# A change to a kernel

A Trainium2 kernel in raw Bass for eight cores. Each change is traced through the code before it is run; then its result is given, and at the end why.

## The inputs

From the reference program:

~~~python
D_MODEL = 1024
BATCH = 8
SEQ = 2048
DEPTH = 1
GRID_W = 64
MEM_LEN = 256
NA_HEADS = 8
NA_HEAD_DIM = 64
NA_WIDTH = NA_HEADS * NA_HEAD_DIM
NA_KH_MAX = 8
NA_KW = 16
NA_QB = 16
NA_KB = 32
HG_HEADS = 4
HG_KDIM = 128
HG_VDIM = 128
HG_QK = HG_HEADS * HG_KDIM
HG_V = HG_HEADS * HG_VDIM
HG_CHUNK = 64
MEM_HEADS = 4
MEM_HEAD_DIM = 128
MEM_WIDTH = MEM_HEADS * MEM_HEAD_DIM
N_BRANCH = 3
D_FF = 4 * D_MODEL
ALPHA = (2.0 * DEPTH) ** 0.25
BETA = (8.0 * DEPTH) ** -0.25
LN_EPS = 1e-5
RMS_EPS = 1e-6
_IN_SIZES = (NA_WIDTH, NA_WIDTH, NA_WIDTH, HG_QK, HG_V, HG_V, HG_QK, HG_QK, MEM_WIDTH, N_BRANCH * D_MODEL)
_IN_COL_SCALE = (1.0, 1.0, BETA, 1.0, BETA, 1.0, 1.0, 1.0, 1.0, 1.0)
IN_COLS = sum(_IN_SIZES)
def setup_inputs(seed: int = 0) -> dict:
    key = jax.random.key(seed)
    ks = jax.random.split(key, 20)
    f32 = jnp.float32
    nrm = lambda k, shape, s: jax.random.normal(k, shape, f32) * s
    col_scale = jnp.asarray(np.concatenate([np.full(n, s, np.float32) for n, s in zip(_IN_SIZES, _IN_COL_SCALE)]))
    mem_kv_scale = jnp.concatenate([jnp.ones((MEM_WIDTH,), f32), jnp.full((MEM_WIDTH,), BETA, f32)])
    return {
        "x": nrm(ks[0], (BATCH, SEQ, D_MODEL), 1.0),
        "mem": nrm(ks[1], (BATCH, MEM_LEN, D_MODEL), 1.0),
        "ln_emb_g": 1.0 + nrm(ks[2], (D_MODEL,), 0.02),
        "ln_emb_b": nrm(ks[3], (D_MODEL,), 0.02),
        "w_in": nrm(ks[4], (DEPTH, D_MODEL, IN_COLS), D_MODEL ** -0.5) * col_scale,
        "na_rpb": nrm(ks[5], (DEPTH, NA_HEADS, 2 * NA_KH_MAX - 1, 2 * NA_KW - 1), 0.02),
        "hg_lb_logits": nrm(ks[6], (2, DEPTH + 1, HG_QK), 0.5),
        "hg_norm_g": 1.0 + nrm(ks[7], (DEPTH, HG_V), 0.02),
        "w_mem_kv": nrm(ks[8], (DEPTH, D_MODEL, 2 * MEM_WIDTH), D_MODEL ** -0.5) * mem_kv_scale,
        "w_branch_na": nrm(ks[9], (DEPTH, NA_WIDTH, D_MODEL), BETA * NA_WIDTH ** -0.5),
        "w_branch_hg": nrm(ks[10], (DEPTH, HG_V, D_MODEL), BETA * HG_V ** -0.5),
        "w_branch_mem": nrm(ks[11], (DEPTH, MEM_WIDTH, D_MODEL), BETA * MEM_WIDTH ** -0.5),
        "w_out": nrm(ks[12], (DEPTH, D_MODEL, D_MODEL), BETA * D_MODEL ** -0.5),
        "ln1_g": 1.0 + nrm(ks[13], (DEPTH, D_MODEL), 0.02),
        "ln1_b": nrm(ks[14], (DEPTH, D_MODEL), 0.02),
        "w_ff1": nrm(ks[15], (DEPTH, D_MODEL, D_FF), BETA * D_MODEL ** -0.5),
        "w_ff2": nrm(ks[16], (DEPTH, D_FF, D_MODEL), BETA * D_FF ** -0.5),
        "ln2_g": 1.0 + nrm(ks[17], (DEPTH, D_MODEL), 0.02),
        "ln2_b": nrm(ks[18], (DEPTH, D_MODEL), 0.02),
    }
~~~

## The kernel

This version passes the check below. Parts that the changes do not touch are left out, as marked.

~~~python
import numpy as np
from contextlib import ExitStack
import concourse.bass as bass
import concourse.mybir as mybir
from concourse.bass_utils import run_bass_kernel_spmd
F32 = mybir.dt.float32
BF16 = mybir.dt.bfloat16
AF = mybir.ActivationFunctionType
ALU = mybir.AluOpType
T = 2048
D = 1024
NT = 16
# ... lines 13 to 16 left out
class Arena:
    def __init__(self, big, cap_bytes):
        self.big = big
        self.cap = cap_bytes
    def at(self, off, shape, dt):
        n = 1
        for s in shape[1:]:
            n *= s
        esz = 4 if dt == F32 else 2
        assert off % 4 == 0
        assert off + n * esz <= self.cap, (off, shape, self.cap)
        ap = self.big[:, off // 2: off // 2 + n * esz // 2]
        if dt == F32:
            ap = ap.bitcast(F32)
        if len(shape) == 3:
            ap = ap.rearrange("p (a b) -> p a b", a=shape[1])
        elif len(shape) == 4:
            ap = ap.rearrange("p (a b c) -> p a b c", a=shape[1], b=shape[2])
        if shape[0] != 128:
            ap = ap[0:shape[0]]
        return ap
# ... lines 38 to 42 left out
        self.top = lo
    def alloc(self, shape, dt):
        n = 1
        for s in shape[1:]:
            n *= s
        nbytes = n * (4 if dt == F32 else 2)
        nbytes = (nbytes + 63) // 64 * 64
        off = self.top
        assert off + nbytes <= self.hi, ("arena overflow", off, nbytes, self.hi)
        self.top += nbytes
        return self.a.at(off, shape, dt)
# ... lines 54 to 61 left out
def _na_mask_tile(j, c):
    rs = lambda r: int(np.clip(r - 4, 0, 24))
    m = np.full((128, 128), NEG, np.float32)
    kc = np.arange(64)[:, None]
    qc = np.arange(64)[None, :]
    c0 = np.clip(qc - 8, 0, 48)
# ... lines 68 to 78 left out
    kc = np.arange(64)[:, None]
# ... lines 80 to 116 left out
CAP = 211968
KB = 1024
class Eng:
# ... lines 120 to 123 left out
    def wait_ge(self, sem, value):
        if value <= 0 or self.passed.get(sem.name, 0) >= value:
            return
        if self.held is not None:
            self.e.wait_ge(self.held[0], self.held[1])
        self.held = (sem, value)
        self.passed[sem.name] = value
    def go(self, ins, sem=None):
        if self.held is not None:
            ins._wait_ge(self.held[0], self.held[1])
            self.held = None
        if sem is not None:
            ins.then_inc(sem, 1)
    def dma(self, out, in_, sem):
        if self.held is not None:
            self.e.wait_ge(self.held[0], self.held[1])
            self.held = None
        self.e.dma_start(out=out, in_=in_).then_inc(sem, 16)
def build_program():
    nc = bass.Bass("TRN2", target_bir_lowering=False)
    def din(name, shape):
        return nc.dram_tensor(name, list(shape), F32, kind="ExternalInput").ap()
    x_d = din("x", [T, D])
    mem_d = din("mem", [256, D])
    lnp_d = din("lnp", [6, D])
# ... lines 149 to 156 stand in the diff
    w_ff1_d = din("w_ff1", [D, 4096])
    w_ff2_d = din("w_ff2", [4096, D])
    ident_d = din("ident", [128, 128])
    hgm_d = din("hgm", [2, 128, 128])
    nab_d = din("nab", [8, 128, 896])
    nam_d = din("nam", [128, 2688])
    lbl_d = din("lbl", [128, 16])
    hgn_d = din("hgn", [128, 4])
    lnpT_d = din("lnpT", [128, 48])
    y_d = nc.dram_tensor("y", [T, D], F32, kind="ExternalOutput").ap()
    with ExitStack() as stack:
        big = stack.enter_context(nc.sbuf_tensor("big", [128, CAP // 2], BF16))
        pp = [stack.enter_context(nc.psum_tensor(f"pp{i}", [128, 1024], F32)) for i in range(4)]
        A = Arena(big, CAP)
        pe, act, dve, pool, sp = Eng(nc.tensor), Eng(nc.scalar), Eng(nc.vector), Eng(nc.gpsimd), Eng(nc.sync)
        def bank(k):
            return pp[k // 2][:, (k % 2) * 512:(k % 2) * 512 + 512]
        def sem(name):
            return stack.enter_context(nc.semaphore(name))
        def wsrc(ap):
            return ap.rearrange("(c p) n -> p c n", p=128)
        cb = Bump(A, 0, 12 * KB)
        ident = cb.alloc([128, 128], F32)
# ... lines 180 to 185 left out
        identb = cb.alloc([128, 128], BF16)
# ... lines 187 to 189 left out
        rec_s = [cb.alloc([128, 8], F32) for _ in range(4)]
# ... lines 191 to 195 left out
        RA, RB, RC, RD, TOP = 20 * KB, 52 * KB, 100 * KB, 132 * KB, CAP
        x0T = A.at(RA, [128, 8, T], BF16)
# ... lines 198 to 202 left out
        y_memT = A.at(RB + 32 * KB, [128, 4, T], BF16)
        ph = Bump(A, RC, TOP)
        wbuf = [ph.alloc([128, 8, 640], BF16) for _ in range(2)]
        ph_mark = ph.top
# ... lines 207 to 220 left out
        HGQ, HGF, HGB, HGO = 0, 1, 2, 3
        hp = Bump(A, RC, TOP)
# ... lines 223 to 233 left out
        hx = Bump(A, RB + 32 * KB, RB + 48 * KB)
        Sbf = [hx.alloc([128, 32, 128], BF16) for _ in range(2)]
        hy = Bump(A, 12 * KB, 20 * KB)
        Rr = [hy.alloc([128, 8, 128], F32) for _ in range(2)]
        hz = Bump(A, cb.top, 12 * KB)
        At = [hz.alloc([128, 2, 2, 128], BF16) for _ in range(2)]
        on = hz.alloc([128, 4, 128], F32)
        Xh = hp.alloc([128, 1024], F32)
        eT = [[hp.alloc([128, 32], F32) for _ in range(2)] for _ in range(2)]
# ... lines 243 to 256 stand in the diff
        sg = [p3.alloc([128, 512], F32) for _ in range(2)]
        macc = [p3.alloc([128, 512], F32) for _ in range(2)]
        tmpm = [p3.alloc([128, 512], F32) for _ in range(2)]
        wmg, wmb = [None, None], [None, None]
        for k in (1, 0):
            wmg[k] = p3.alloc([128, 8, 384], BF16)
            wmb[k] = p3.alloc([128, 4, 384], BF16)
        x1 = [A.at((179 + 4 * i if i < 7 else 171 + 4 * (i - 7) if i < 9 else 151 + 4 * (i - 9) if i < 14
                    else 92 + 4 * (i - 14)) * KB, [128, D], F32) for i in range(NT)]
# ... lines 266 to 276 left out
        d_const, d_gb = sem("d_const"), sem("d_gb")
        g_eps, v_lb, a_lb, v_om = sem("g_eps"), sem("v_lb"), sem("a_lb"), sem("v_om")
        d_x0 = [sem(f"d_x0_{i}") for i in range(NX)]
        d_id, v_g0, v_x0 = sem("d_id"), sem("v_g0"), sem("v_x0")
        v_st0, v_ag0, a_sq0, v_rc0, v_nm0 = (sem(n) for n in ("v_st0", "v_ag0", "a_sq0", "v_rc0", "v_nm0"))
        a_ln0, p_tr0, a_x0T = sem("a_ln0"), sem("p_tr0"), sem("a_x0T")
        d_wna = [sem(f"d_wna{i}") for i in range(3)]
        d_mask, d_nab = sem("d_mask"), [sem("d_nab0"), sem("d_nab1")]
        g_ones, p_naw, a_nae, g_bias = sem("g_ones"), sem("p_naw"), sem("a_nae"), sem("g_bias")
        p_sc, v_sc, a_pT, p_av, a_av = (sem(n) for n in ("p_sc", "v_sc", "a_pT", "p_av", "a_av"))
        v_rcn, v_yst, p_yna, a_yna = (sem(n) for n in ("v_rcn", "v_yst", "p_yna", "a_yna"))
        d_whs, d_whv = [sem(f"d_whs{i}") for i in range(4)], sem("d_whv")
        g_scm, p_hgw, a_hge, g_idb = sem("g_scm"), sem("p_hgw"), sem("a_hge"), sem("g_idb")
        a_G, g_K, v_I, a_X, v_kt, a_E, v_qt, g_eT = (sem(n) for n in (
            "a_G", "g_K", "v_I", "a_X", "v_kt", "a_E", "v_qt", "g_eT"))
        g_vz, d_vb, p_T, a_T, p_kv, v_R, g_S = (sem(n) for n in ("g_vz", "d_vb", "p_T", "a_T", "p_kv", "v_R", "g_S"))
# ... lines 293 to 301 stand in the diff
        d_wo, d_g1, p_o3, v_o3 = sem("d_wo"), sem("d_g1"), sem("p_o3"), sem("v_o3")
        v_st1, v_ag1, a_sq1, v_rc1, v_g1 = (sem(n) for n in ("v_st1", "v_ag1", "a_sq1", "v_rc1", "v_g1"))
        v_x1, a_x1b, p_tr1, a_x1T = (sem(n) for n in ("v_x1", "a_x1b", "p_tr1", "a_x1T"))
        d_w1, d_w2, d_g2 = [sem("d_w1_0"), sem("d_w1_1")], [sem(f"d_w2_{i}") for i in range(3)], sem("d_g2")
        p_f, a_rl, v_h, p_y, v_y = (sem(n) for n in ("p_f", "a_rl", "v_h", "p_y", "v_y"))
        v_st2, v_ag2, a_sq2, v_rc2, v_g2 = (sem(n) for n in ("v_st2", "v_ag2", "a_sq2", "v_rc2", "v_g2"))
        v_out, d_y = sem("v_out"), sem("d_y")
# ... lines 309 to 315 left out
        for tb in range(1, 4):
# ... lines 317 to 320 left out
        na_order = [x[1:] for x in start_order if x[0] == "p"]
        def na_group(tb, r):
            return na_order.index((tb, r))
        na_heads = [(hb, h, j) for hb in range(4) for h in (2 * hb, 2 * hb + 1) for j in range(NT)]
        HV0, HV1 = 10, 6
# ... lines 326 to 333 stand in the diff
        hg_tiles = []
        for m in range(8):
            hg_tiles += [7 - m, 8 + m] if m % 2 == 0 else [7 - m, 8 + m]
        def hg_slot(i):
            b = (7 - i) // 2 if i < 8 else (i - 8) // 2
# ... lines 339 to 345 left out
        def Q(ap, qr):
            return ap[:, qr * 512:(qr + 1) * 512]
# ... lines 348 to 383 left out
        def sp_program():
            for i in range(NT):
                sp.wait_ge(v_x0, i - NX + 1)
# ... lines 387 to 395 left out
            sp.dma(namask, nam_d, d_mask)
            for h in range(8):
                sp.wait_ge(g_bias, 5 * (h - 1))
                sp.dma(nabias[h % 2], nab_d[h], d_nab[h % 2])
            for h in range(4):
                sp.wait_ge(p_kv, 16 * h)
                sp.wait_ge(a_hge, 28)
                sp.wait_ge(g_vz, 1)
# ... lines 404 to 417 stand in the diff
                    sp.wait_ge(g_m, 64)
                elif i >= 7:
                    sp.wait_ge(p_br, 84)
                if i == 9:
                    sp.dma(g1, lnp_d[2:3, :].to_broadcast([128, D]), d_g1)
                    sp.dma(b1, lnp_d[3:4, :].to_broadcast([128, D]), d_g1)
                sp.dma(x1[i], x_d[i * 128:(i + 1) * 128, :], d_x1[i])
            sp.wait_ge(v_r3, 16)
            sp.dma(g2, lnp_d[4:5, :].to_broadcast([128, D]), d_g2)
            sp.dma(b2, lnp_d[5:6, :].to_broadcast([128, D]), d_g2)
            for i in range(NT):
                sp.wait_ge(v_out, i + 1)
                sp.dma(y_d[i * 128:(i + 1) * 128, :], x1[i], d_y)
            sp.e.wait_ge(d_y, 16 * NT)
        def pool_program():
# ... lines 433 to 459 left out
            def load_w(kind, h):
                pool.wait_ge(p_hgw, hg_index(kind, h - 1, 3) + 1)
# ... lines 462 to 467 left out
            def hg_eT(h, d):
                pool.wait_ge(a_E, 2 * (2 * h + d) + 2)
                pool.wait_ge(g_S, 16 * (h - 1))
# ... lines 471 to 479 left out
            pool.go(e.memset(vblk, 0.0), g_vz)
            for qr in range(4):
                hg_K(0, 0, qr)
            hg_eT(0, 0)
            for qr in range(4):
# ... lines 485 to 491 stand in the diff
                    load_w(HGF, 1)
                    load_w(HGB, 1)
                    load_w(HGQ, 1)
                for k in range(8):
                    n = 4 if k < 7 else 3
                    for d in range(2):
                        pool.wait_ge(v_R, 62 * h + 2 * (4 * k + n - 1) + d + 1)
                        pool.wait_ge(g_eT, 2 * h + d + 1)
# ... lines 500 to 506 left out
                if h + 1 < 4:
                    load_w(HGO, h + 1)
                    if h + 2 < 4:
                        load_w(HGF, h + 2)
                    hg_eT(h + 1, 0)
# ... lines 512 to 531 stand in the diff
                if 1 <= j and j + 1 < 8:
                    pool.wait_ge(p_br, 12 * j)
                    pool.dma(wmg[(j + 1) % 2], wsrc(w_mg_d[j + 1]), d_wm[(j + 1) % 2])
                    pool.dma(wmb[(j + 1) % 2], wsrc(w_mb_d[j + 1]), d_wm[(j + 1) % 2])
                for tb in range(4):
# ... lines 537 to 562 left out
        def pe_program():
            e = nc.tensor
            def x0_T(i):
                bk = bank(6 + i % 2).bitcast(BF16)
# ... lines 567 to 569 left out
                for kc in range(8):
                    pe.go(e.transpose(out=bk[:, kc * 128:(kc + 1) * 128], in_=xb[i % 4][:, kc * 128:(kc + 1) * 128],
                                      identity=identb), p_tr0 if kc == 7 else None)
            def na_proj(tb, r):
                g = na_group(tb, r)
                bk = bank(g % 6)
# ... lines 576 to 614 left out
            for hb in range(4):
# ... lines 616 to 621 left out
                for j4 in range(4):
                    n = 4 * hb + j4
                    bk = bank(6 + n % 2)
                    pe.wait_ge(v_yst, hb + 1)
                    pe.wait_ge(a_yna, n - 1)
                    for q in range(4):
                        pe.go(e.transpose(out=bk[:, q * 128:(q + 1) * 128], in_=yst[:, j4 * 4 + q, :], identity=ident),
                              p_yna if q == 3 else None)
            pe.wait_ge(a_yna, 16)
            def hg_proj(kind, h, n):
# ... lines 632 to 645 stand in the diff
                    pe.go(m, p_hgw if kc == 7 else None)
            def hg_T(h, b):
                if b == 1 and h >= 1:
                    pe.wait_ge(v_y3, 4 * h)
                elif b >= 1:
                    pe.wait_ge(a_T, 4 * h + b)
                elif h >= 1:
                    pe.wait_ge(v_y3, 4 * h - 1)
                pe.wait_ge(g_idb, 1)
                pe.wait_ge(v_kt, 2 * (2 * h) + 1 + b // 2)
                pe.wait_ge(v_kt, 2 * (2 * h + 1) + 1 + b // 2)
                bk = bank(5).bitcast(BF16)
# ... lines 658 to 663 left out
            def hg_KV(h, n):
                pe.wait_ge(a_T, 4 * h + n // 4 + 1)
                pe.wait_ge(d_vb, 32 * (h + 1))
                if n < 2:
                    pe.wait_ge(v_At, 8 * h)
                else:
                    pe.wait_ge(v_R, 62 * h + 4 * (n - 1))
# ... lines 671 to 675 left out
            def hg_A(h, m):
                if m < 2:
                    pe.wait_ge(v_R, 62 * h + 60 + 2 * m)
                else:
                    pe.wait_ge(v_At, 8 * h + m - 1)
                pe.wait_ge(v_qt, 4 * h + 4)
# ... lines 682 to 688 left out
            def hg_O(h, m):
                for s in range(2):
                    i = hg_tiles[2 * m + s]
                    b, place = hg_slot(i)
                    pe.wait_ge(v_At, 8 * h + m + 1)
                    pe.wait_ge(a_on, 4 * h + b - 1)
                    pe.wait_ge(g_S, 16 * h + max(2 * ((2 * i) // 4) + 1, 2 * ((31 - 2 * i - 1) // 4) + 2))
# ... lines 696 to 708 left out
            def hg_yT(h, b):
                pe.wait_ge(a_on, 4 * h + b + 1)
# ... lines 711 to 714 left out
                else:
                    pe.wait_ge(v_y3, 4 * h + b)
# ... lines 717 to 729 left out
            for h in range(4):
                hg_T(h, 0)
                for n in range(NT):
                    hg_KV(h, n)
                    if n < 4 and h + 1 < 4:
                        hg_proj(HGF, h + 1, n)
                    if n % 4 == 1 and n < 13:
                        if n == 1 and h >= 1:
                            hg_yT(h - 1, 3)
# ... lines 739 to 744 stand in the diff
                        hg_A(h, m + 1)
                    hg_O(h, m)
# ... lines 747 to 818 stand in the diff
                for tb in range(4):
                    for b in range(3):
                        n = 12 * j + 3 * tb + b
                        tsl = slice(tb * 512, (tb + 1) * 512)
                        pe.wait_ge(a_gate, n - 3)
                        for kc in range(8):
                            pe.go(e.matmul(out=bank((2 * n) % 8), lhsT=wmg[j % 2][:, kc, b * 128:(b + 1) * 128],
                                           rhs=x0T[:, kc, tsl], start=(kc == 0), stop=(kc == 7)),
# ... lines 827 to 836 left out
            for x in tail_order:
                b, n = tail_bank[x], tail_cnt[x]
                bk = bank(b)
                if b in last:
                    pe.wait_ge(last[b][0], last[b][1])
                if x[0] == "o":
                    _, i, hf = x
# ... lines 844 to 857 left out
                elif x[0] == "f":
                    _, g, fb, tb = x
# ... lines 860 to 866 left out
                else:
                    _, g, i, hf = x
# ... lines 869 to 877 left out
        def act_program():
            e = nc.scalar
            def copy(out, in_, s, func=AF.Copy, scale=1.0):
                act.go(e.activation(out=out, in_=in_, func=func, scale=scale), s)
            act.wait_ge(g_eps, 2)
            def ln0_sqrt(i):
                act.wait_ge(v_ag0, i + 1)
                act.go(e.activation(out=lnst[:, i, 2:3], in_=lnst[:, i, 1:2], func=AF.Sqrt, bias=epsln[:, 0:1],
                                    scale=1.0), a_sq0)
# ... lines 887 to 890 left out
            def na_evict(tb, r):
                g = na_group(tb, r)
                act.wait_ge(p_naw, g + 1)
                bk = bank(g % 6)
                if r < 8:
                    copy((qT if r < 4 else kT)[:, r % 4, tb * 512:(tb + 1) * 512], bk, a_nae,
                         scale=(0.125 if r < 4 else 1.0))
# ... lines 898 to 909 left out
            for hb in range(4):
                u0 = 32 * hb
                for u in range(u0, u0 + 34):
# ... lines 913 to 917 left out
                    if u >= u0 + 2:
# ... lines 919 to 921 left out
                        copy(ystraw[:, na_heads[k][2], na_heads[k][1] % 2, :], bank(6 + k % 2)[:, 0:66], a_av)
                for j4 in range(4):
                    n = 4 * hb + j4
                    act.wait_ge(p_yna, n + 1)
                    copy(y_naT[:, hb, j4 * 512:(j4 + 1) * 512], bank(6 + n % 2), a_yna)
            def hg_evict(kind, h, n):
                G = hg_index(kind, h, n)
                act.wait_ge(p_hgw, G + 1)
# ... lines 930 to 935 stand in the diff
                elif kind == HGO:
                    act.wait_ge(v_y3, 4 * h)
                    copy(Q(sogT, n), bk, a_hge, func=AF.Silu)
                else:
                    act.wait_ge(v_kt, 2 * (2 * h + (kind == HGB)))
                    copy(Q(sK, n), bk, a_hge, func=AF.Sigmoid)
            def hg_G(h, d, qr):
                col = d * 4 + h
                act.wait_ge(a_hge, hg_index(HGF if d == 0 else HGB, h, qr) + 1)
                act.wait_ge(v_om, 1)
                act.wait_ge(a_lb, 1)
                act.wait_ge(v_qt, 2 * (2 * h + d))
                act.wait_ge(g_eT, 2 * h + d)
                act.go(e.activation(out=Q(GI, qr), in_=Q(sK, qr), func=AF.Ln, bias=lbv[:, col:col + 1],
                                    scale=omv[:, col:col + 1]), a_G)
            def hg_X(h, d, j):
                n = 2 * (2 * h + d) + j
                act.wait_ge(v_I, n + 1)
                act.wait_ge(v_kt, n)
                copy(Xh, H2(GI, half_of(d, j)), a_X, func=AF.Exp, scale=-1.0)
            def hg_E(h, d, j):
                act.wait_ge(v_I, 2 * (2 * h + d) + j + 1)
                copy(H2(GI, half_of(d, j)), H2(GI, half_of(d, j)), a_E, func=AF.Exp)
# ... lines 959 to 962 left out
            def hg_norm(h, b):
                B = 4 * h + b
                bk = bank(6 + b % 2)
                act.wait_ge(p_o, 2 * B + 2)
                for q in range(4):
                    act.go(e.activation(out=junk[:, q, :], in_=bk[:, q * 128:(q + 1) * 128], func=AF.Square,
                                        accum_out=ssq[B % 2][:, q:q + 1]), a_sq if q == 3 else None)
                act.wait_ge(a_sq, B + 1)
                act.go(e.activation(out=rsd[B % 2], in_=ssq[B % 2], func=AF.Ln, bias=epsrms[:, 0:1], scale=1.0 / 128.0),
                       a_rl1)
                act.wait_ge(a_rl1, B + 1)
                act.go(e.activation(out=rsd[B % 2], in_=rsd[B % 2], func=AF.Exp, scale=-0.5), a_rsd)
                act.wait_ge(a_rsd, B + 1)
                act.wait_ge(p_yT, B)
                for q in range(4):
                    act.go(e.activation(out=on[:, q, :], in_=bk[:, q * 128:(q + 1) * 128], func=AF.Copy,
                                        scale=rsd[B % 2][:, q:q + 1]), a_on if q == 3 else None)
# ... lines 980 to 999 left out
            for h in range(4):
                more = h + 1 < 4
                hg_ktok(h, 0)
                for n in range(4):
                    if more:
                        hg_evict(HGF, h + 1, n)
                    if n == 1:
                        hg_ktok(h, 1)
# ... lines 1008 to 1017 stand in the diff
                        hg_E(h + 1, 0, j)
                    for n in range(4):
                        hg_evict(HGQ, h + 1, n)
                    for n in range(4):
# ... lines 1022 to 1063 stand in the diff
            for n in range(96):
                act.wait_ge(p_gate, n + 1)
                act.wait_ge(v_m, n - 1)
                copy(sg[n % 2], bank((2 * n) % 8), a_gate, func=AF.Sigmoid)
            def relu(x):
                n = tail_cnt[x]
# ... lines 1070 to 1076 left out
            for i in range(NT + 2):
# ... lines 1078 to 1086 left out
                if i < NT:
                    act.wait_ge(v_ag1, i + 1)
                    act.go(e.activation(out=lncol(i % 6, 14), in_=lncol(i % 6, 13), func=AF.Sqrt, bias=epsln[:, 0:1],
                                        scale=1.0), a_sq1)
# ... lines 1091 to 1095 left out
            for i in range(NT):
                act.wait_ge(v_ag2, i + 1)
                act.go(e.activation(out=lncol(i % 6, 14), in_=lncol(i % 6, 13), func=AF.Sqrt, bias=epsln[:, 0:1],
                                    scale=1.0), a_sq2)
        def dve_program():
            e = nc.vector
            def tt(out, in0, in1, op, s):
                dve.go(e.tensor_tensor(out=out, in0=in0, in1=in1, op=op), s)
# ... lines 1104 to 1135 left out
            for hb in range(4):
                for u in range(32 * hb, 32 * hb + 32):
                    _, h, j = na_heads[u]
# ... lines 1139 to 1169 left out
            def hg_qt(h, d, j):
                hv = half_of(d, j)
                dve.wait_ge(a_E, 2 * (2 * h + d) + j + 1)
                dve.wait_ge(a_hge, hg_index(HGQ, h, 2 * hv + 1) + 1)
                dve.wait_ge(p_o, 8 * (h - 1))
                tt(H2(qt[h % 2][d], hv), H2(q32, hv), H2(GI, hv), ALU.mult, v_qt)
            def hg_states(h, n):
                for si in range(2):
# ... lines 1178 to 1180 left out
                    for d in range(2):
# ... lines 1182 to 1184 left out
                        dve.wait_ge(g_S, 16 * h + (2 * ((o - 8) // 4) + d + 1 if o >= 8 else 0))
                        if o == 0:
                            dve.go(e.tensor_copy(out=Rr[d][:, 0, :], in_=kv), v_R)
                        else:
                            dve.wait_ge(g_eT, 2 * h + d + 1)
                            dve.wait_ge(v_R, 62 * h + 2 * (o - 1) + d + 1)
# ... lines 1191 to 1193 left out
            def hg_mask(h, m):
                dve.wait_ge(p_A, 8 * h + m + 1)
                dve.wait_ge(p_o, 8 * h + m - 1)
# ... lines 1197 to 1200 left out
            def hg_y(h, b):
                dve.wait_ge(p_yT, 4 * h + b + 1)
                dve.wait_ge(a_hge, hg_index(HGO, h, 3) + 1)
# ... lines 1204 to 1213 left out
            for h in range(4):
                more = h + 1 < 4
# ... lines 1216 to 1223 left out
                for m in range(8):
# ... lines 1225 to 1230 left out
                    if m in (4, 6):
                        hg_y(h, (m - 4) // 2)
                    if more and m in (6, 7):
                        hg_kt(h + 1, 1, m - 6)
                if more:
                    for j in range(2):
# ... lines 1237 to 1251 stand in the diff
                dve.go(e.scalar_tensor_tensor(out=x1[k], in0=x1[k], scalar=lnst[:, k, 0:1], in1=gbuf, op0=ALU.subtract,
                                              op1=ALU.mult), v_rg)
                dve.wait_ge(v_rg, k + 1)
                dve.go(e.scalar_tensor_tensor(out=x1[k], in0=x1[k], scalar=lnst[:, k, 3:4], in1=bbuf, op0=ALU.mult,
                                              op1=ALU.add), v_r3)
# ... lines 1257 to 1280 left out
            def square(x):
                n = tail_cnt[x]
                _, g, fb, tb = x
# ... lines 1284 to 1287 left out
            def add_y(x):
                n = tail_cnt[x]
                _, g, i, hf = x
                xa = x1[i][:, hf * 512:(hf + 1) * 512]
                bk = bank(tail_bank[x])
# ... lines 1293 to 1319 left out
            for x in tail_order[tail_order.index(("f", 0, 0, 3)):]:
                if x[0] == "f":
                    square(x)
                else:
                    add_y(x)
                    _, g, i, hf = x
# ... lines 1326 to 1337 left out
def _prep_shared(inp):
    f = lambda a: np.ascontiguousarray(np.asarray(a, dtype=np.float32))
    w_in = f(inp["w_in"])[0]
    sh = {}
    sh["lnp"] = f(np.stack([inp["ln_emb_g"], inp["ln_emb_b"], inp["ln1_g"][0], inp["ln1_b"][0],
                            inp["ln2_g"][0], inp["ln2_b"][0]], axis=0))
    rows = lambda w: w.reshape(8, 128, w.shape[1]).transpose(1, 0, 2).reshape(128, 8 * w.shape[1])
    sh["w_na"] = f(np.stack([rows(w_in[:, 512 * i:512 * (i + 1)]) for i in range(3)]))
    part = lambda w: w.reshape(8, 128, w.shape[1]).transpose(1, 0, 2).reshape(128, 8 * w.shape[1])
# ... lines 1347 to 1354 stand in the diff
        mg.append(np.concatenate([w_in[:, 4608 + b * 1024 + j * 128: 4608 + b * 1024 + (j + 1) * 128]
                                  for b in range(3)], axis=1))
        mb.append(np.concatenate([np.asarray(wbr[b])[:, j * 128:(j + 1) * 128] for b in range(3)], axis=1))
    sh["w_mg"] = f(np.stack(mg, axis=0))
    sh["w_mb"] = f(np.stack(mb, axis=0))
    sh["w_out"] = f(inp["w_out"][0])
    sh["w_ff1"] = f(inp["w_ff1"][0])
    sh["w_ff2"] = f(inp["w_ff2"][0])
# ... lines 1363 to 1373 left out
def kernel(**inputs):
# ... lines 1375 to 1377 left out
    sh = _prep_shared(inputs)
# ... lines 1379 to 1390 left out
~~~

## The check

Each version is built for the chip and then run in the instruction-level simulator with its race detector on. The run must end, and the outputs must be finite and agree with the reference within bounds. A version can fail by a data race, a semaphore race, a deadlock, NaN or inf, wrong values, a read of memory that it has not written, or a refusal by the build. The simulator fills memory that was never written with NaN and refuses most reads of bytes that still belong to an earlier tile. The race detector takes semaphore waits and drains, with what follows from them, as order. Queue order serves between TensorE's matmuls and transposes, except in the row-tile case below; on another engine it does not order a compute instruction's write after an earlier compute instruction's read, whatever the distance. It also counts as data races, when nothing orders them, two engines on one PSUM bank and 32-partition quadrant, reads included; two matmuls from different row tiles of one tiling mode into one bank and quadrant; and two Pool instructions in which different Q7 cores both read or both write the same 16 partitions, the cores being counted from each operand's start partition. A wait on an engine's compute instruction covers its earlier compute instructions. Most reads of SBUF or PSUM bytes last written under another tensor's name are refused, padding included.

## Change 1, to the kernel above

~~~diff
--- before.py
+++ after.py
@@ -149,8 +149,8 @@
     w_na_d = din("w_na", [3, 128, 4096])
     w_hgs_d = din("w_hgs", [4, 4, 128, 1024])
     w_hgv_d = din("w_hgv", [128, 4096])
-    w_mq_d = din("w_mq", [D, 512])
-    w_mkv_d = din("w_mkv", [D, 1024])
+    w_mq_d = din("w_mq", [128, 4096])
+    w_mkv_d = din("w_mkv", [2, 128, 4096])
     w_mg_d = din("w_mg", [8, D, 384])
     w_mb_d = din("w_mb", [8, 512, 384])
     w_out_d = din("w_out", [D, D])
@@ -243,14 +243,16 @@
         ssq = [hp.alloc([128, 4], F32) for _ in range(2)]
         rsd = [hp.alloc([128, 4], F32) for _ in range(2)]
         junk = hz.alloc([128, 4, 128], BF16)
-        ph.top = ph_mark
-        memst = [ph.alloc([128, D], F32) for _ in range(2)]
-        memT = ph.alloc([128, 8, 256], BF16)
-        kmT = ph.alloc([128, 4, 256], BF16)
-        vma = ph.alloc([128, 2, 4, 130], BF16)
-        qmT = ph.alloc([128, 4, T], BF16)
-        pm = [ph.alloc([128, 8, 512], BF16) for _ in range(2)]
-        ystm = [ph.alloc([128, 512], F32) for _ in range(2)]
+        memst = [A.at(RC + 56 * KB + 4 * KB * i, [128, D], F32) for i in range(2)]
+        wmk, wmv = A.at(RC + 40 * KB, [128, 8, 512], BF16), A.at(RC + 48 * KB, [128, 8, 512], BF16)
+        wmq = A.at(RC + 64 * KB, [128, 8, 512], BF16)
+        memT = Xh.bitcast(BF16).rearrange("p (a b) -> p a b", a=8)
+        kmT = A.at(RC, [128, 4, 256], BF16)
+        vma = A.at(RC + 2 * KB, [128, 2, 4, 130], BF16)
+        qmT = [A.at(RC + o * KB, [128, T], BF16) for o in (80, 84, 40, 44)]
+        pm = [A.at(RC + (16 + 8 * i) * KB, [128, 8, 512], BF16) for i in range(2)]
+        ybm = [A.at(RC + 8 * KB + KB * i, [128, 512], BF16) for i in range(3)]
+        rcm = [A.at(RC + 11 * KB + 64 * i, [128, 2], F32) for i in range(2)]
         mergedT = A.at(RC, [128, 8, T], BF16)
         wout = A.at(RD, [128, 8, D], BF16)
         p3 = Bump(A, 149 * KB, 179 * KB)
@@ -293,9 +295,8 @@
         p_A, v_At, p_o, a_sq, a_rl1, a_rsd, a_on, p_yT, v_y3 = (sem(n) for n in (
             "p_A", "v_At", "p_o", "a_sq", "a_rl1", "a_rsd", "a_on", "p_yT", "v_y3"))
         d_wkv, d_wmq, d_mem = [sem("d_wk"), sem("d_wv")], sem("d_wmq"), [sem("d_mem0"), sem("d_mem1")]
-        g_one2, p_mT, a_mT, p_mk, a_mk = (sem(n) for n in ("g_one2", "p_mT", "a_mT", "p_mk", "a_mk"))
-        p_ms, a_pm, p_mo, v_mr, v_ym, p_ymT, a_ymT = (sem(n) for n in (
-            "p_ms", "a_pm", "p_mo", "v_mr", "v_ym", "p_ymT", "a_ymT"))
+        g_one2, p_ms, a_pm, p_mo, v_mr, v_ym, p_ymT, a_ymT = (sem(n) for n in (
+            "g_one2", "p_ms", "a_pm", "p_mo", "v_mr", "v_ym", "p_ymT", "a_ymT"))
         d_wm = [sem("d_wm0"), sem("d_wm1")]
         p_gate, p_br, a_gate, v_m, g_m = (sem(n) for n in ("p_gate", "p_br", "a_gate", "v_m", "g_m"))
         d_x1, a_gs, v_rg, v_r3 = [sem(f"d_x1_{i}") for i in range(NT)], sem("a_gs"), sem("v_rg"), sem("v_r3")
@@ -326,8 +327,10 @@
         def hg_index(kind, h, n):
             if kind == "v":
                 return 8 + n if n < HV0 else 12 + n
+            if kind in ("mt", "mk", "mv", "mq"):
+                return {"mt": 76, "mk": 84, "mv": 88, "mq": 90}[kind] + n
             if kind == HGO:
-                return 28 + 16 * h + n + (4 if h < 3 else 0)
+                return 28 + 16 * h + n + 4
             if h == 0:
                 return {HGQ: 0, HGF: 4, HGB: 8 + HV0}[kind] + n
             return 28 + 16 * (h - 1) + {HGF: 0, HGQ: 8, HGB: 12}[kind] + n
@@ -404,14 +407,16 @@
                 for sub in range(2):
                     sp.dma(vblk[sub * 64:sub * 64 + 64, :, sub * 128:sub * 128 + 128],
                            vh[sub * 64:sub * 64 + 64, :, h * 128:(h + 1) * 128], d_vb)
-            sp.wait_ge(p_yT, 16)
-            sp.wait_ge(p_hgw, 80)
-            sp.wait_ge(v_y3, 16)
+            sp.wait_ge(g_eT, 8)
+            sp.wait_ge(v_qt, 16)
+            for mc in range(2):
+                sp.dma(memst[mc], mem_d[mc * 128:(mc + 1) * 128, :], d_mem[mc])
+            sp.wait_ge(v_R, 62 * 4)
+            sp.wait_ge(g_S, 64)
             sp.dma(gbuf, lnp_d[0:1, :].to_broadcast([128, D]), d_gb)
             sp.dma(bbuf, lnp_d[1:2, :].to_broadcast([128, D]), d_gb)
-            for mc in range(2):
-                sp.dma(memst[mc], mem_d[mc * 128:(mc + 1) * 128, :], d_mem[mc])
-            sp.wait_ge(p_ymT, 16)
+            sp.wait_ge(p_ms, 32)
+            sp.wait_ge(v_y3, 16)
             for i in range(NT):
                 if i >= 9:
                     sp.wait_ge(p_br, 96)
@@ -485,7 +490,16 @@
                 hg_K(0, 1, qr)
             hg_eT(0, 1)
             for h in range(4):
-                if h >= 1 and h < 3:
+                if h == 3:
+                    pool.wait_ge(v_qt, 16)
+                    pool.wait_ge(v_kt, 16)
+                    pool.wait_ge(p_o, 24)
+                    pool.dma(wmk.rearrange("p c n -> p (c n)"), w_mkv_d[0], d_wkv[0])
+                    pool.dma(wmv.rearrange("p c n -> p (c n)"), w_mkv_d[1], d_wkv[1])
+                    pool.dma(wmq.rearrange("p c n -> p (c n)"), w_mq_d, d_wmq)
+                    pool.wait_ge(p_hgw, hg_index(HGB, 3, 3) + 1)
+                    pool.go(e.memset(vma[:, :, :, 128:130], 1.0), g_one2)
+                elif h >= 1:
                     load_w(HGB, h + 1)
                     load_w(HGQ, h + 1)
                 elif h == 0:
@@ -512,20 +526,12 @@
                     for qr in range(4):
                         hg_K(h + 1, 1, qr)
                     hg_eT(h + 1, 1)
-            pool.wait_ge(p_hgw, 80)
-            pool.wait_ge(a_hge, 80)
-            pool.wait_ge(p_yT, 16)
-            pool.wait_ge(v_y3, 16)
-            pool.go(e.memset(vma[:, :, :, 128:130], 1.0), g_one2)
-            pool.dma(wbuf[0][:, :, 0:512], wsrc(w_mkv_d[:, 0:512]), d_wkv[0])
-            pool.dma(wbuf[1][:, :, 0:512], wsrc(w_mkv_d[:, 512:1024]), d_wkv[1])
-            pool.wait_ge(p_mk, 4)
-            pool.dma(wbuf[0][:, :, 0:512], wsrc(w_mq_d), d_wmq)
-            pool.wait_ge(p_ymT, 16)
-            pool.wait_ge(a_ymT, 16)
+            pool.wait_ge(p_hgw, 106)
+            pool.wait_ge(p_A, 32)
             for j in range(2):
                 pool.dma(wmg[j], wsrc(w_mg_d[j]), d_wm[j])
                 pool.dma(wmb[j], wsrc(w_mb_d[j]), d_wm[j])
+            pool.wait_ge(p_ms, 32)
             for hf in range(2):
                 pool.dma(wout[:, :, hf * 512:(hf + 1) * 512], wsrc(w_out_d[:, hf * 512:(hf + 1) * 512]), d_wo)
             for j in range(8):
@@ -632,14 +638,36 @@
                 G = hg_index(kind, h, n)
                 bk = bank(G % 3)
                 pe.wait_ge(a_hge, G - 2)
+                if kind == "mt":
+                    mc, half = n // 2, n % 2
+                    pe.wait_ge(d_mem[mc], 16)
+                    for q in range(4):
+                        kc = half * 4 + q
+                        pe.go(e.transpose(out=bk[:, q * 128:(q + 1) * 128], in_=memst[mc][:, kc * 128:(kc + 1) * 128],
+                                          identity=ident), p_hgw if q == 3 else None)
+                    return
                 if kind == "v":
                     pe.wait_ge(d_whv, 16)
+                elif kind in ("mk", "mv"):
+                    pe.wait_ge(d_wkv[kind == "mv"], 16)
+                    pe.wait_ge(a_hge, hg_index("mt", 3, 3) + 1)
+                elif kind == "mq":
+                    pe.wait_ge(d_wmq, 16)
                 else:
                     pe.wait_ge(d_whs[kind], 16 * (h + 1))
                 for kc in range(8):
                     if kind == "v":
                         m = e.matmul(out=bk, lhsT=x0T[:, kc, n * 128:(n + 1) * 128], rhs=whv[:, kc, :],
                                      start=(kc == 0), stop=(kc == 7))
+                    elif kind == "mk":
+                        m = e.matmul(out=bk[:, 0:256], lhsT=wmk[:, kc, n * 128:(n + 1) * 128], rhs=memT[:, kc, :],
+                                     start=(kc == 0), stop=(kc == 7))
+                    elif kind == "mv":
+                        m = e.matmul(out=bk, lhsT=memT[:, kc, n * 128:(n + 1) * 128], rhs=wmv[:, kc, :],
+                                     start=(kc == 0), stop=(kc == 7))
+                    elif kind == "mq":
+                        m = e.matmul(out=bk, lhsT=wmq[:, kc, (n // 4) * 128:(n // 4 + 1) * 128],
+                                     rhs=x0T[:, kc, (n % 4) * 512:(n % 4 + 1) * 512], start=(kc == 0), stop=(kc == 7))
                     else:
                         m = e.matmul(out=bk, lhsT=whs[kind][:, kc, :], rhs=x0T[:, kc, n * 512:(n + 1) * 512],
                                      start=(kc == 0), stop=(kc == 7))
@@ -739,6 +767,14 @@
                         hg_T(h, n // 4 + 1)
                     if 5 <= n < 9:
                         hg_proj(HGO, h, n - 5)
+                    if h == 3 and n in (2, 3):
+                        hg_proj("mt", 3, 2 * (n - 2))
+                        hg_proj("mt", 3, 2 * (n - 2) + 1)
+                    if h == 3 and n in (10, 11):
+                        hg_proj("mk", 3, 2 * (n - 10))
+                        hg_proj("mk", 3, 2 * (n - 10) + 1)
+                    if h == 3 and n in (13, 14):
+                        hg_proj("mv", 3, n - 13)
                 hg_A(h, 0)
                 for m in range(8):
                     if m + 1 < 8:
@@ -747,72 +783,54 @@
                     if h + 1 < 4 and m < 4:
                         for n in range(2 * (m % 2), 2 * (m % 2) + 2):
                             hg_proj(HGQ if m < 2 else HGB, h + 1, n)
+                    if h == 3:
+                        hg_proj("mq", 3, 2 * m)
+                        hg_proj("mq", 3, 2 * m + 1)
                     if m in (3, 5, 7):
                         hg_yT(h, (m - 3) // 2)
             hg_yT(3, 3)
-            pe.wait_ge(a_hge, 80)
+            def mem_scores(tb, hd):
+                k = 4 * tb + hd
+                pe.wait_ge(a_pm, k - 1)
+                for mc in range(2):
+                    pe.go(e.matmul(out=pp[k % 2][:, mc * 512:(mc + 1) * 512], lhsT=kmT[:, hd, mc * 128:(mc + 1) * 128],
+                                   rhs=qmT[hd][:, tb * 512:(tb + 1) * 512], start=True, stop=True), p_ms)
+            def mem_out(i):
+                tb, q = i // 4, i % 4
+                for hp in range(2):
+                    o = 2 * i + hp
+                    pe.wait_ge(a_pm, 4 * tb + 2 * hp + 2)
+                    pe.wait_ge(v_ym, o - 1)
+                    for hd in (2 * hp, 2 * hp + 1):
+                        for mc in range(2):
+                            pe.go(e.matmul(out=bank(4 + o % 2)[:, (hd % 2) * 130:(hd % 2) * 130 + 130],
+                                           lhsT=pm[tb % 2][:, hd * 2 + mc, q * 128:(q + 1) * 128], rhs=vma[:, mc, hd, :],
+                                           start=(mc == 0), stop=(mc == 1)), p_mo if mc == 1 and hd % 2 == 1 else None)
+            def mem_T(i):
+                pe.wait_ge(v_ym, 2 * i + 2)
+                pe.wait_ge(a_ymT, i // 2 - 1)
+                for hd in range(4):
+                    c0 = hd * 256 + (i % 2) * 128
+                    pe.go(e.transpose(out=bank(6 + (i // 2) % 2).bitcast(BF16)[:, c0:c0 + 128],
+                                      in_=ybm[i % 3][:, hd * 128:(hd + 1) * 128], identity=identb),
+                          p_ymT if hd == 3 else None)
+            pe.wait_ge(a_hge, 106)
+            pe.wait_ge(v_At, 32)
+            pe.wait_ge(a_on, 16)
             pe.wait_ge(v_y3, 16)
-            pe.wait_ge(a_on, 16)
-            pe.wait_ge(v_At, 32)
-            for n in range(4):
-                mc, half = n // 2, n % 2
-                pe.wait_ge(d_mem[mc], 16)
-                for q in range(4):
-                    kc = half * 4 + q
-                    pe.go(e.transpose(out=bank(4 + n)[:, q * 128:(q + 1) * 128], in_=memst[mc][:, kc * 128:(kc + 1) * 128],
-                                      identity=ident), p_mT if q == 3 else None)
-            pe.wait_ge(a_mT, 4)
-            for n in range(6):
-                bk = bank(n % 4)
-                pe.wait_ge(a_mk, n - 3)
-                pe.wait_ge(d_wkv[0 if n < 4 else 1], 16)
-                for kc in range(8):
-                    if n < 4:
-                        m = e.matmul(out=bk[:, 0:256], lhsT=wbuf[0][:, kc, n * 128:(n + 1) * 128], rhs=memT[:, kc, :],
-                                     start=(kc == 0), stop=(kc == 7))
-                    else:
-                        m = e.matmul(out=bk, lhsT=memT[:, kc, (n - 4) * 128:(n - 3) * 128], rhs=wbuf[1][:, kc, 0:512],
-                                     start=(kc == 0), stop=(kc == 7))
-                    pe.go(m, p_mk if kc == 7 else None)
-            pe.wait_ge(d_wmq, 16)
-            for g in range(16):
-                hd, tb = g // 4, g % 4
-                n = 6 + g
-                pe.wait_ge(a_mk, n - 3 if g < 4 else n - 7)
-                bk = bank([4, 5, 6, 7, 0, 1, 2, 3][g % 8])
-                for kc in range(8):
-                    pe.go(e.matmul(out=bk, lhsT=wbuf[0][:, kc, hd * 128:(hd + 1) * 128],
-                                   rhs=x0T[:, kc, tb * 512:(tb + 1) * 512], start=(kc == 0), stop=(kc == 7)),
-                          p_mk if kc == 7 else None)
-            pe.wait_ge(a_mk, 22)
             pe.wait_ge(g_one2, 1)
-            for tb in range(4):
-                for n in range(8):
-                    hd, mc = n // 2, n % 2
-                    s = 8 * tb + n
-                    pe.wait_ge(a_pm, s - 3)
-                    pe.go(e.matmul(out=bank(s % 4), lhsT=kmT[:, hd, mc * 128:(mc + 1) * 128],
-                                   rhs=qmT[:, hd, tb * 512:(tb + 1) * 512], start=True, stop=True), p_ms)
-                pe.wait_ge(a_pm, 8 * tb + 8)
-                for q in range(4):
-                    i = tb * 4 + q
-                    for hd in range(4):
-                        n = 5 * i + hd
-                        o = 4 * i + hd
-                        pe.wait_ge(v_ym, o - 3 if hd == 3 or i == 0 else o - 2)
-                        pe.wait_ge(a_ymT, i - 1 if hd == 3 else i)
-                        for mc in range(2):
-                            pe.go(e.matmul(out=bank(4 + n % 4)[:, 0:130],
-                                           lhsT=pm[tb % 2][:, hd * 2 + mc, q * 128:(q + 1) * 128], rhs=vma[:, mc, hd, :],
-                                           start=(mc == 0), stop=(mc == 1)), p_mo if mc == 1 else None)
-                    n = 5 * i + 4
-                    pe.wait_ge(v_ym, 4 * i + 4)
-                    for k in range(4):
-                        pe.go(e.transpose(out=bank(4 + n % 4)[:, k * 128:(k + 1) * 128],
-                                          in_=ystm[i % 2][:, k * 128:(k + 1) * 128], identity=ident),
-                              p_ymT if k == 3 else None)
-            pe.wait_ge(a_ymT, 16)
-            pe.wait_ge(v_ym, 64)
+            for hd in range(4):
+                mem_scores(0, hd)
+            for i in range(NT):
+                if i + 4 < NT:
+                    mem_scores(i // 4 + 1, i % 4)
+                mem_out(i)
+                if i >= 1:
+                    mem_T(i - 1)
+            mem_T(NT - 1)
+            pe.wait_ge(a_ymT, 8)
+            pe.wait_ge(v_ym, 32)
+            pe.wait_ge(a_pm, 16)
             yTs = [y_naT, y_hgT, y_memT]
             for j in range(8):
                 pe.wait_ge(d_wm[j % 2], 32 * (j // 2 + 1))
@@ -930,6 +948,15 @@
                 bk = bank(G % 3)
                 if kind == "v":
                     copy(vh[:, n, :], bk, a_hge)
+                elif kind == "mt":
+                    copy(memT[:, (n % 2) * 4:(n % 2) * 4 + 4, (n // 2) * 128:(n // 2 + 1) * 128],
+                         bk.rearrange("p (a b) -> p a b", a=4), a_hge)
+                elif kind == "mk":
+                    copy(kmT[:, n, :], bk[:, 0:256], a_hge)
+                elif kind == "mv":
+                    copy(vma[:, n, :, 0:128], bk.rearrange("p (h d) -> p h d", h=4), a_hge)
+                elif kind == "mq":
+                    copy(Q(qmT[n // 4], n % 4), bk, a_hge)
                 elif kind == HGQ:
                     act.wait_ge(v_qt, 4 * h)
                     copy(Q(q32, n), bk, a_hge, func=AF.Silu)
@@ -1008,10 +1035,18 @@
                 if more:
                     for qr in range(4):
                         hg_G(h + 1, 0, qr)
+                else:
+                    for n in range(4):
+                        hg_evict("mt", h, n)
                 hg_ktok(h, 2)
                 for n in range(4):
                     hg_evict(HGO, h, n)
                 hg_ktok(h, 3)
+                if not more:
+                    for n in range(4):
+                        hg_evict("mk", h, n)
+                    for n in range(2):
+                        hg_evict("mv", h, n)
                 if more:
                     for j in range(2):
                         hg_X(h + 1, 0, j)
@@ -1022,42 +1057,31 @@
                         hg_evict(HGB, h + 1, n)
                     for qr in range(4):
                         hg_G(h + 1, 1, qr)
-                hg_norm(h, 0)
-                if more:
-                    hg_X(h + 1, 1, 0)
-                    hg_E(h + 1, 1, 0)
-                hg_norm(h, 1)
-                if more:
-                    hg_X(h + 1, 1, 1)
-                    hg_E(h + 1, 1, 1)
-                hg_norm(h, 2)
-                hg_norm(h, 3)
-            for n in range(4):
-                mc, half = n // 2, n % 2
-                act.wait_ge(p_mT, n + 1)
-                copy(memT[:, half * 4:half * 4 + 4, mc * 128:(mc + 1) * 128],
-                     bank(4 + n).rearrange("p (a b) -> p a b", a=4), a_mT)
-            for n in range(6):
-                act.wait_ge(p_mk, n + 1)
-                if n < 4:
-                    copy(kmT[:, n, :], bank(n % 4)[:, 0:256], a_mk)
-                else:
-                    copy(vma[:, n - 4, :, 0:128], bank(n % 4).rearrange("p (h d) -> p h d", h=4), a_mk)
-            for g in range(16):
-                hd, tb = g // 4, g % 4
-                act.wait_ge(p_mk, 6 + g + 1)
-                copy(qmT[:, hd, tb * 512:(tb + 1) * 512], bank([4, 5, 6, 7, 0, 1, 2, 3][g % 8]), a_mk)
-            for tb in range(4):
-                for n in range(8):
-                    s = 8 * tb + n
-                    act.wait_ge(p_ms, s + 1)
-                    act.wait_ge(p_mo, 16 * (tb - 1))
-                    copy(pm[tb % 2][:, n, :], bank(s % 4), a_pm, func=AF.Exp, scale=128.0 ** -0.5)
-                for q in range(4):
-                    i = tb * 4 + q
-                    act.wait_ge(p_ymT, i + 1)
-                    copy(y_memT[:, 0:4, i * 128:(i + 1) * 128],
-                         bank(4 + (5 * i + 4) % 4).rearrange("p (a b) -> p a b", a=4), a_ymT)
+                for b in range(4):
+                    if not more:
+                        for n in range(4 * b, 4 * b + 4):
+                            hg_evict("mq", h, n)
+                    hg_norm(h, b)
+                    if more and b < 2:
+                        hg_X(h + 1, 1, b)
+                        hg_E(h + 1, 1, b)
+            def mem_exp(k):
+                act.wait_ge(p_ms, 2 * k + 2)
+                act.wait_ge(p_mo, 8 * (k // 4 - 1))
+                copy(pm[(k // 4) % 2].rearrange("p a n -> p (a n)")[:, (k % 4) * 1024:(k % 4 + 1) * 1024], pp[k % 2][:, :], a_pm,
+                     func=AF.Exp, scale=128.0 ** -0.5)
+            def mem_evict(t):
+                act.wait_ge(p_ymT, 2 * t + 2)
+                copy(y_memT[:, 0:4, t * 256:(t + 1) * 256],
+                     bank(6 + t % 2).bitcast(BF16).rearrange("p (a b) -> p a b", a=4), a_ymT)
+            for k in range(4):
+                mem_exp(k)
+            for i in range(NT):
+                if i + 4 < NT:
+                    mem_exp(i + 4)
+                if i >= 3 and i % 2 == 1:
+                    mem_evict((i - 3) // 2)
+            mem_evict(7)
             act.wait_ge(d_gb, 64)
             for t in (gbuf, bbuf):
                 copy(t, t, a_gs, scale=ALPHA)
@@ -1237,15 +1261,15 @@
                         hg_qt(h + 1, 1, j)
                 hg_y(h, 2)
             hg_y(3, 3)
-            for o in range(64):
-                i, hd = o // 4, o % 4
-                bk = bank(4 + (5 * i + hd) % 4)
+            for o in range(32):
+                i, hp = o // 2, o % 2
+                av = bank(4 + o % 2)[:, 0:260].rearrange("p (h d) -> p h d", h=2)
                 dve.wait_ge(p_mo, o + 1)
-                dve.wait_ge(p_ymT, i - 1)
-                dve.go(e.reciprocal(out=rec_s[hd][:, 1:2], in_=bk[:, 128:129]), v_mr)
+                dve.go(e.reciprocal(out=rcm[o % 2].unsqueeze(2), in_=av[:, :, 128:129]), v_mr)
                 dve.wait_ge(v_mr, o + 1)
-                dve.go(e.tensor_scalar(out=ystm[i % 2][:, hd * 128:(hd + 1) * 128], in0=bk[:, 0:128],
-                                       scalar1=rec_s[hd][:, 1:2], scalar2=None, op0=ALU.mult), v_ym)
+                dve.wait_ge(p_ymT, i - 2)
+                tt(ybm[i % 3][:, hp * 256:(hp + 1) * 256].rearrange("p (h d) -> p h d", h=2), av[:, :, 0:128],
+                   rcm[o % 2].unsqueeze(2).to_broadcast([128, 2, 128]), ALU.mult, v_ym)
             def resid(k):
                 dve.wait_ge(a_gs, 2)
                 dve.wait_ge(d_x1[k], 16)
@@ -1347,8 +1371,9 @@
     sh["w_hgs"] = f(np.stack([np.stack([part(w_in[:, base + h * 128: base + (h + 1) * 128])
                                         for base in (1536, 3072, 3584, 2560)]) for h in range(4)]))
     sh["w_hgv"] = f(part(w_in[:, 2048:2560]))
-    sh["w_mq"] = f(w_in[:, 4096:4608])
-    sh["w_mkv"] = f(inp["w_mem_kv"][0])
+    sh["w_mq"] = f(part(w_in[:, 4096:4608]))
+    w_kv = f(inp["w_mem_kv"])[0]
+    sh["w_mkv"] = f(np.stack([part(w_kv[:, 0:512]), part(w_kv[:, 512:1024])]))
     wbr = [inp["w_branch_na"][0], inp["w_branch_hg"][0], inp["w_branch_mem"][0]]
     mg, mb = [], []
     for j in range(8):
~~~

### Trace

1. Hunks in order.
 - `w_mq`, `w_mkv` become partition-major.
 - The memory buffers move to fixed offsets: `memst`, `wmk`, `wmv`, `wmq`, `memT` (= `Xh`), `kmT`, `vma`, `qmT`, `pm`, `ybm`, `rcm`.
 - Semaphores `p_mT`, `a_mT`, `p_mk`, `a_mk` go.
 - `hg_index` gains mt/mk/mv/mq, and HGO of head 3 shifts by 4.
 - SP: new waits before `memst`, `gbuf` and `x1`.
 - Pool: weight DMAs and the ones memset move into head 3; `wmg` and `wout` waits change.
 - PE, ACT: memory projections join the `p_hgw`/`a_hge` stream on banks G%3; attention is pipelined on pp[0], pp[1], banks 4 to 7.
 - DVE: 32 paired normalisations into bf16 `ybm`.
 - Host: weights packed with `part`.

2. Does the index match both issue orders? HGB of head 3 ends at 28+32+12+3 = 75. Then come mt 76..79, HGO 28+48+4 = 80..83, mk 84..87, mv 88..89, mq 90..105, for a total of 106. PE at h=3: mt at n=2,3; HGO at n=5..8; mk at 10,11; mv at 13,14; mq two per m. ACT evicts mt, HGO, mk, mv, then four mq before each norm. The orders agree, and `a_hge >= G-2` frees bank G%3. Heads 0 to 2 keep their numbers (HGO 32, 48, 64).

3. Can that interleaving hang? mt 3 (G=79) needs `a_hge` 77, so ACT must have passed `hg_ktok(3,1)`, whose transposes PE issues at n=1, before mt. `d_mem` needs `g_eT` 8 and `v_qt` 16, both finished by the head-2 iterations of Pool and DVE. The Pool waits `v_qt` 16, `v_kt` 16, `p_o` 24 and `p_hgw` 76 likewise need only head-2 work. In the m loop, mq7 (m=3) needs `a_hge` 95, so mq4 must be evicted, after norm 0, which needs `p_o` 26 (O at m=1) and `p_yT` 12. mq11 (m=5) needs 99, so mq8, after norm 1: `p_o` 28 and `p_yT` 13, the latter issued at m=3. mq15 (m=7) needs 103, so mq12, after norm 2: `p_o` 30 and `p_yT` 14, from m=5. Norm 3 needs yT(3,2), issued after mq15. No cycle.

4. Do the extra projections touch a PSUM bank in use? They stay on banks 0 to 2. `hg_T` uses bank 5 and its `v_y3` waits fit yT sharing it; norm and O use 6 and 7; A's first waits on `v_R` fit banks shared with KV. The exact A and KV bank lines are left out, but projections already ran beside A at m<4.

5. Who owned the new bytes?
 - `memT` is `Xh`. Its DVE readers are done at `v_kt` 16. SP's `v_qt` 16 follows them on DVE, and mt evicts follow `d_mem`.
 - `vma` is 2080 bytes, ending at RC+4128, which spills past a third 2 KiB weight. Pool's wait for HGB 3,3 precedes the memset, and the ones columns 128:130 are disjoint from ACT's 0:128.
 - `qmT[2]`, `qmT[3]` lie on `wmk`. ACT writes them after `p_hgw` of mq, which covers all mk reads on PE.
 - The waits before `memst` (`g_eT`, `v_qt`) and before the weights (`v_qt`, `v_kt`, `p_o` 24) fit 8 KiB tenants of that kind, but the `hp` allocation lines are left out, so the tenants of RC+40..88 KiB cannot be named.

6. Are the later loads clear? `wmg`/`wmb` span 161..179 KiB, i.e. RC+61..79. `memst` and `wmq` are free once `p_hgw` is 106; `p_A` 32 is for an unseen tenant of RC+72..79. `wout` is RC+32..48, over `qmT[2..3]`: `p_ms` 32 is all 16×2 score matmuls. `x1[0]` starts at RC+79, over `qmT[0]`, behind that same wait. PE issues scores only after `v_y3` 16 and `a_on` 16, so the head-3 norm operands are finished. `gbuf`'s location is unseen; its waits `v_R` 248 and `g_S` 64 are complete totals.

7. Scores and exp. k uses pp[k%2], waiting `a_pm` k-1, i.e. exp k-2 done. ACT waits `p_ms` 2k+2 and reads [128,1024] over two banks; the Trainium skill (Advanced Engine Details) says one instruction may read several PSUM banks. For k=8, `pm[0]` is rewritten after `p_mo` 8, the outputs of i=0..3. PE issues k=8 at i=4, after those, so it proceeds. The last, k=15, waits `p_mo` 16.

8. `mem_out`: two heads share bank 4+o%2 at columns 0 and 130. The second head's start clears the written bits of the bank. The Trainium skill (PSUM) says bits, not data, are cleared, and the first head's two matmuls are already issued in order, so its sum stays. The bank is reused after `v_ym` o-1, tensor_tensor o-2.

9. Does the `reciprocal` at o overwrite `rcm[o%2]` while tensor_tensor o-2 may still read it on the same engine? DVE has no direct `v_ym` wait. It waits `p_mo` o+1, posted by a matmul after PE passed `v_ym >= o-1`, which is completion of tensor_tensor o-2. Ordered through PE. The `v_mr` wait covers the read after write. Only one tensor input is in PSUM, and shapes are [128,2,128] against a broadcast [128,2,1].

10. `ybm[i%3]` is rewritten after `p_ymT` i-2, which covers transpose i-3. Transposes are bf16 in, out and identity; column hd*256+(i%2)*128 matches the eviction's 4×256 layout and token t*256. PE waits `a_ymT` i//2-1 for the bank; ACT evicts t at i=2t+3, after PE issued T(2t+1) at iteration 2t+2. The last eviction is t=7 with `p_ymT` 16. At the end PE waits `a_ymT` 8, `v_ym` 32, `a_pm` 16 before gate matmuls reuse every bank and `mergedT` takes RC..RC+32 KiB.

11. Values: `part` gives [p, c*512+n], the layout the [128,8,512] tiles index; mk uses columns 0..511, mv the rest. `memT` is filled as (half*4+q, mc*128) and contracted over kc. Every element of `memT`, `kmT`, `vma` 0:130 and `qmT` is written before its read (`a_hge` 80, `a_hge` 106, `g_one2`).

12. The counts, banks and rings close. The riskiest new access is the early overlay of `hp` regions during head 3, closed as far as printed by `v_qt` 16, `v_kt` 16, `p_o` 24, `g_eT` 8 and `p_A` 32; the residual risk is a data race there from an unseen tenant. The forecast is a pass.

Verdict before the run: it passes the check (chance of passing: 77 in 100).

### Result

The version passed the check. It also gave the right result on a Trainium2 chip.

## Why change 1 passed

A near version failed with a data race:

~~~text
RaceCondition: Single-core race (core 0)
WRITE(big) without proper synchronization with prior op WRITE(big) that updates d_wo to 16, but this WRITE only waited on d_wo >= 0. The prior op is SDMA packets on SWDGE queue 0 (qPoolDynamic) engines 0,1,2,3,4,5,6,7,8,9,10,11,12,13,14,15 (#27 on engine 0).
Prior Instruction I-388 :  PL DMACopy out=[dt.bfloat16@big_set+67584:[[105984, 128], [1024, 8], [1, 512]]] in=[dt.float32@w_out_set:[[1024, 128], [131072, 8], [1, 512]]] queue=qPoolDynamic mode=Copy oob_is_err=True cce_op=AluOpType.bypass single_packet=False ant_dge_precooked=False  update:S[d_wo]+=16
[cut]
~~~

From that version to this one:

~~~diff
--- before.py
+++ after.py
@@ -252,6 +252,6 @@
         qmT = [A.at(RC + o * KB, [128, T], BF16) for o in (80, 84, 40, 44)]
         pm = [A.at(RC + (16 + 8 * i) * KB, [128, 8, 512], BF16) for i in range(2)]
-        ybm = [A.at(RC + 32 * KB + KB * i, [128, 512], BF16) for i in range(3)]
-        rcm = [A.at(RC + 35 * KB + 64 * i, [128, 2], F32) for i in range(2)]
+        ybm = [A.at(RC + 8 * KB + KB * i, [128, 512], BF16) for i in range(3)]
+        rcm = [A.at(RC + 11 * KB + 64 * i, [128, 2], F32) for i in range(2)]
         mergedT = A.at(RC, [128, 8, T], BF16)
         wout = A.at(RD, [128, 8, D], BF16)
~~~

The tightest place is the late reuse of RD. `wout = A.at(RD, [128, 8, D], BF16)` fills RC+32 to RC+48 KiB, and Pool starts loading it after `pool.wait_ge(p_ms, 32)`. That count closes the scores only: the last `mem_scores`, k=15, is issued at i=11, before `mem_out(11)`, so DVE still writes `ybm` and `rcm` for i=11 to 15 at least, and nothing there waits on `d_wo`.

The version holds because `ybm` is at `RC + 8 * KB`, through RC+11 KiB, with `rcm` right after. This is above `vma` (end RC+4128 bytes) and below `pm` (RC+16 KiB), outside `wout`. Those bytes later fall to `mergedT`, but PE passes `pe.wait_ge(v_ym, 32)` and `pe.wait_ge(a_ymT, 8)` before the first gate matmul; the `mergedT` writes are on left-out lines.

The near version had `ybm` at `RC + 32 * KB`. The message's prior write, I-388, starts at element 67584, which is byte 135168, or 132 KiB = RD: the first half of `wout`, in 1 KiB pieces every 2 KiB. `ybm[0]` and `ybm[2]` lie exactly on such pieces. The second write, with `d_wo >= 0`, is cut from the message. The repair moves only `ybm` and `rcm`, and `rcm` at RC+35 KiB lay in the other half of `wout`, so that write is the DVE multiply into `ybm[0]` or `ybm[2]`. The rule, that a write over bytes that an earlier DMA writes must be ordered after that DMA's completion, as by a wait on its semaphore, comes from the message.

The trace in hindsight. The forecast was right. Steps 9 and 10 decided most: they close the `rcm` and `ybm` rings through `p_mo` and `p_ymT`, and step 10 puts `v_ym` 32 before `mergedT`. No step that the forecast rests on is false. One phrase in step 5 is loose: RC+4128 bytes is 32 bytes above RC+4 KiB, so if the 2 KiB weights begin at RC, `vma` reaches into the third and not past it; the wait for HGB 3,3 is not affected. Step 6 tested `wout` against `qmT[2..3]` only and never set it against `ybm` or `rcm`, whose placement at RC+8 to RC+11 KiB is what the near version lacked. Steps 4, 5 and 6 rested on left-out lines: the A and KV banks, the tenants of `hp`, the place of `gbuf`. Step 12 named the `hp` overlay as the riskiest access; the simulator pass settles that doubt for the checker, and the chip run gave right values.

To carry over. When a buffer is placed by hand and a later load is released by a count from an earlier pipeline stage, check that no buffer still written by the later stages lies inside that load's bytes.
